# A change to a kernel

A Trainium2 kernel in raw Bass. Each change is traced through the code before it is run; then its result is given, and at the end why.

## The inputs

From the reference program:

~~~python
D_MODEL = 1024
BATCH = 1
SEQ = 256
DEPTH = 1
GRID_W = 64
CTX_LEN = 256
ATT_HEADS = 8
ATT_KV_HEADS = 2
ATT_GROUP = ATT_HEADS // ATT_KV_HEADS
ATT_HEAD_DIM = 64
ATT_WIDTH = ATT_HEADS * ATT_HEAD_DIM
ATT_KV_WIDTH = ATT_KV_HEADS * ATT_HEAD_DIM
WINDOW = 128
BLOCK = 128
ROPE_BASE = 10000.0
HG_WIDTH = D_MODEL // 2
HG_EXPAND = 128
HG_HEADS = HG_WIDTH // HG_EXPAND
CHUNK = 64
D_FF = 2816
N_MOD = 9
IN_WIDTH = ATT_WIDTH + 2 * ATT_KV_WIDTH + 5 * HG_WIDTH + 2 * D_MODEL
EPS = 1e-6
NEG_INF = -1e30
DEPTH_2 = 2
Q_BLOCK = 128
NEG_INF_2 = -1e30
LN_EPS = 1e-5
RMS_EPS = 1e-6
MLA_HEADS = 4
MLA_Q_RANK = 256
MLA_KV_RANK = 128
MLA_NOPE = 64
MLA_ROPE = 32
MLA_V = 64
ROPE_THETA = 10000.0
SB_HEADS = 4
SB_DIM = 64
SW_Q_HEADS = 8
SW_KV_HEADS = 2
SW_DIM = 64
SW_WINDOW = 128
DF_HEADS = 4
DF_DIM = 32
DF_VDIM = 2 * DF_DIM
A_WIDTH = MLA_HEADS * MLA_V
B_WIDTH = SB_HEADS * SB_DIM
C_WIDTH = SW_Q_HEADS * SW_DIM
D_WIDTH = DF_HEADS * DF_VDIM
N_BRANCH = 4
N_EXPERTS = 32
TOP_K = 2
def setup_inputs(seed=0):
    out = dict(first_inputs(seed))
    for name, value in second_inputs(seed + 1).items():
        if name != "x":
            out[name + "_2"] = value
    return out
def setup_inputs(seed=0):
    import zlib
    import numpy as np
    out = dict(_drawn_inputs(seed))
    spreads = {}
    factors = {'norm_pre': 3.391,
     'norm_post': 3.667,
     'attn_sink': 8.0,
     'hgrn_lb_fwd': 4.74,
     'hgrn_lb_bwd': 3.657,
     'hgrn_norm': 4.477,
     'mla_q_norm_2': 8.0,
     'mla_kv_norm_2': 8.0,
     'sw_sinks_2': 7.076,
     'df_lq1_2': 5.989,
     'df_lk1_2': 4.456,
     'df_lq2_2': 8.0,
     'df_lk2_2': 8.0,
     'df_subln_2': 8.0,
     'b_gate_2': 8.0,
     'ln1_b_2': 2.895,
     'ln2_b_2': 3.519}
    for name, (base, spread) in spreads.items():
        noise = np.random.default_rng([zlib.crc32(name.encode()), seed]).standard_normal(out[name].shape)
        drawn = base * np.exp(spread * noise) if base else spread * noise
        out[name] = __import__('jax').numpy.asarray(drawn.astype(out[name].dtype))
    for name, factor in factors.items():
        out[name] = (out[name] * factor).astype(out[name].dtype)
    return out
~~~

## The kernel

This version passes the check below. Parts that the changes do not touch are left out, as marked.

~~~python
from contextlib import ExitStack
import concourse.bass as bass
import numpy as np
from concourse import mybir
P = 128
D = 1024
KD = D // P
T = 256
D_FF = 2816
FT = D_FF // P
EPS = 1e-6
LN_EPS = 1e-5
BANK = 512
# ... lines 14 to 19 left out
NEG = -1e30
LAYERS = 2
ALPHA = (2 * LAYERS) ** 0.25
EXPERTS, GROUPS, PER_GROUP, D_EXPERT = 32, 8, 4, 256
# ... lines 24 to 43 left out
    def take(self, *banks):
        jobs = []
        for b in banks:
            jobs.append((b, self.used[b]))
            self.used[b] += 1
        return jobs
class Units:
# ... lines 51 to 53 left out
    def add(self, n, dmas=1):
        first = len(self.dmas)
        self.dmas += [dmas] * n
        return first
    def loaded(self, u):
        return 16 * sum(self.dmas[v] for v in range(u % self.SLOTS, u + 1, self.SLOTS))
def shape_constants():
    f32 = np.float32
    i = np.arange(P)
    s, t = i[:, None], i[None, :]
    masks = []
    for m in LEVELS:
        masks.append((s // (2 * m) == t // (2 * m)) & (s % (2 * m) < m) & (t % (2 * m) >= m))
    masks += [x.T for x in masks]
    masks.append(s == t)
    pair_masks = np.stack(masks, 1).astype(f32)
    q = np.arange(T)
    gap = q[:, None] - q[None, :]
    tok = lambda a: np.ascontiguousarray(a.reshape(2, P, -1).transpose(1, 0, 2).astype(f32))
    window = np.zeros((T, 2 * T), f32)
    window[:, :T] = np.where(np.abs(gap) <= WINDOW, 0.0, NEG)
    causal = tok(np.where(gap >= 0, 0.0, NEG))
    slide = tok(np.where((gap >= 0) & (gap < P), 0.0, NEG))
    freqs = f32(10000.0) ** (-np.arange(16, dtype=f32) / f32(16))
    row, col = q // GRID_W, q % GRID_W
    ang = np.concatenate([row[:, None].astype(f32) * freqs, col[:, None].astype(f32) * freqs], 1)
    rope = tok(np.concatenate([np.cos(ang), np.sin(ang)], 1))
    reset = np.ones((P, 4 * P), f32)
    reset[:, ::P] = 0.0
    keys_first = np.stack([(q[:, None] < q[None, :])[k * P:(k + 1) * P] for k in range(2)], 1)
# ... lines 84 to 94 stand in the diff
    )
def build_program(nc, io, stop=None):
    fp32 = mybir.dt.float32
# ... lines 98 to 103 left out
    mm = nc.tensor.matmul
# ... lines 105 to 107 left out
    ts = nc.vector.tensor_scalar
    stt = nc.vector.scalar_tensor_tensor
    copy = nc.vector.tensor_copy
    with ExitStack() as ctx:
# ... lines 112 to 116 left out
        X = sb("X", [P, 4, D])
        G = sb("G", [P, 4, D])
        cols = sb("cols", [P, N_COLS])
        ident = sb("ident", [P, P])
        pair_mask = sb("pair_mask", [P, 2 * len(LEVELS) + 1, P], u8)
        masks = sb("masks", [P, 4, 2 * T])
        reset = masks[:, 0, :]
        window = masks[:, 1:3, :]
        causal = masks[:, 0, :].rearrange("p (t n) -> p t n", t=2)
        slide_gap = masks[:, 1, :].rearrange("p (t n) -> p t n", t=2)
        causal_gap = masks[:, 2, :].rearrange("p (t n) -> p t n", t=2)
        sb_mask = masks[:, 3, :].rearrange("p (t n) -> p t n", t=2)
        rope1 = sb("rope1", [P, 2, 2, 32])
        th = sb("th", [P, 2, BANK])
        tmp = sb("tmp", [P, 2, BANK])
        junk = sb("junk", [P, BANK])
        sc = sb("sc", [P, KD, 2])
        mod = sb("mod", [P, 9, KD, 2])
        gain = sb("gain", [P, 3, KD, 2])
# ... lines 136 to 149 left out
        later = sb("later", [P, P])
        ones = sb("ones", [P, P])
        iota = sb("iota", [P, P])
# ... lines 153 to 156 left out
        inv_freq = sb("inv_freq", [P, 16])
        pos_i = sb("pos_i", [P, 2], i32)
        pos = sb("pos", [P, 2])
        lam_init = sb("lam_init", [P, LAYERS])
# ... lines 161 to 181 left out
        def region(start, *dims):
            n = int(np.prod(dims))
            v = arena[:, start:start + n]
            if len(dims) == 1:
                return v
            names = "abcd"[:len(dims)]
            return v.rearrange(f"p ({' '.join(names)}) -> p {' '.join(names)}", **dict(zip(names, dims)))
# ... lines 189 to 194 left out
        consts_loaded = sem("consts_loaded")
        c_tanh_ready = sem("c_tanh_ready")
        silu_c_ready = sem("silu_c_ready")
# ... lines 198 to 202 left out
        gain_ready = sem("gain_ready")
# ... lines 204 to 263 left out
        def acquire(eng, job):
            bank, use = job
            if not (isinstance(use, int) and use == 0):
                eng.wait_ge(bank_free[bank], use)
            return PS[bank]
        def filled(eng, job):
            bank, use = job
            eng.wait_ge(bank_full[bank], use + 1)
            return PS[bank]
        def emptied(eng, job):
            bank, use = job
            eng.wait_ge(bank_free[bank], use + 1)
        def full(job):
            return bank_full[job[0]], 1
        def free(job):
            return bank_free[job[0]], 1
# ... lines 280 to 301 stand in the diff
            def __init__(self, n, banks):
                self.first = [jobs.used[b] for b in banks]
                self.banks = banks
                for _ in range(n):
                    jobs.take(*banks)
            def __call__(self, i, k):
# ... lines 308 to 314 stand in the diff
        J_HI = jobs.take(6, 7, 0, 1)
        J_AK = jobs.take(2, 3)
        J_AQ = jobs.take(4, 5)
        J_HG = jobs.take(6, 7)
        J_KT, J_KV, J_LEV, J_DIAG, J_GATE = [], [], [], [], []
        for d in range(2):
            if d == 1:
                J_HF.append(jobs.take(2, 3, 4, 5))
            J_KT.append([])
            J_KV.append([])
            for i in range(3):
                J_KT[d].append(jobs.take(2 * (i % 2))[0])
                J_KV[d].append(jobs.take(2 * (i % 2) + 1)[0])
            J_LEV.append([])
            for li in range(len(LEVELS)):
                J_LEV[d].append(jobs.take(*((0, 1) if li % 2 == 0 else (2, 3))))
                if li < 4:
                    J_GATE.append(jobs.take(4 + li)[0])
            J_DIAG.append(jobs.take(4, 5))
# ... lines 334 to 338 left out
        for b in range(2):
            J_S.append([jobs.take(h % 4)[0] for h in range(HEADS)])
            J_PV.append(jobs.take(6)[0])
            J_PT.append([jobs.take(4 + h % 2)[0] for h in range(HEADS)])
            J_OT.append(jobs.take(7)[0])
# ... lines 344 to 358 left out
        for _ in range(PASSES * PER_GROUP - 1):
# ... lines 360 to 394 left out
        for n, (kind, _) in enumerate((("mla", 0), ("mla", 1), ("sw", 0), ("sw", 1), ("df", 0), ("df", 1))):
# ... lines 396 to 421 left out
        def j_gather(p, half, first=False):
            return 6 + half, first_use[6 + half] + (0 if first else p * 3 - 2)
        def j_scatter(p, t, half, last=False):
            return 6 + half, first_use[6 + half] + (p * 3 + (t + (1 if last else 2)))
        for n, uses in enumerate((2, 2, 4, 1, 1, 1, 3, 3)):
# ... lines 427 to 438 left out
        def loaded(eng, u, g=0):
            value = units.loaded(u)
            if not isinstance(g, int):
                value = g * (16 * units.dmas[u]) + value
            eng.wait_ge(slot_loaded[u % 4], value)
            return ring[:, u % 4, :]
        def released(eng, u, g=0):
            value = u // 4 + g
            if not (isinstance(value, int) and value == 0):
                eng.wait_ge(slot_free[u % 4], value)
            return ring[:, u % 4, :]
# ... lines 450 to 456 stand in the diff
        BB = region(1024, 4, 4 * P)
        KK = region(3072, 4, 4 * P)
        VHG = region(5120, 4, 4 * P)
# ... lines 460 to 476 left out
        SGH = G[:, 0:2, :].rearrange("p t (a n) -> p (t a) n", n=T)
# ... lines 478 to 482 left out
        KZ = region(8192, 4, 4 * P)
        MERGED = region(10240, KD, T)
        YT2 = region(13312, 2, D)
# ... lines 486 to 492 stand in the diff
        CTOK = region(0, 2, C_Q + C_KV + C_ROPE)
        CT = region(1024, 3, T)
        W_UQ = region(2048, 2, MLA_HEADS * MLA_DIM)
# ... lines 496 to 513 left out
        HBIAS = region(20800, 32)
# ... lines 515 to 538 left out
        GW = region(2176, 2, EXPERTS + PER_GROUP)
        SLOT = region(2304, 2, PASSES)
# ... lines 541 to 543 left out
        SUM = region(2700, 2, D)
        SOFT = [("mla", 0), ("mla", 1), ("sw", 0), ("sw", 1), ("df", 0), ("df", 1)]
        MAPS = dict(mla=4, sw=8, df=8)
        OUT_HEADS = dict(mla=4, sw=8, df=4)
        SCALE = dict(mla=MLA_DIM ** -0.5, sw=HD ** -0.5, df=32.0 ** -0.5)
        BRANCH = dict(mla=0, sb=1, sw=2, df=3)
        def probs_before(n):
            return sum(OUT_HEADS[kind] // 2 for kind, _ in SOFT[:n])
        def maps_before(n):
            return sum(MAPS[kind] for kind, _ in SOFT[:n])
        N_MAPS, N_PAIRS = maps_before(6), probs_before(6)
        @block.sync
        def _(sp):
            def columns(w, first, n):
                return w[:, first:first + n].rearrange("(k p) n -> p k n", p=P)
            def load(u, dst, src, g=0):
# ... lines 560 to 568 stand in the diff
                    for part in range(2):
# ... lines 570 to 585 stand in the diff
                v = released(sp, U_MIX + n)
                load(U_MIX + n, slot(v, KD, width), columns(io["mix_w_in"], first, width))
            for u, w in ((U_WOA, io["w_o_attn"]), (U_WOH, io["w_o_hgrn"])):
                v = released(sp, u)
                load(u, slot(v, 4, D), w.rearrange("(k p) n -> p k n", p=P))
            for half in range(2):
                v = released(sp, U_WOUT + half)
                load(U_WOUT + half, slot(v, KD, BANK), columns(io["w_out"], half * BANK, BANK))
            ffn_in(U_FF2A, io["ffn2_w_in"])
            ffn_out(U_FF2B, io["ffn2_w_out"])
            with sp.Fori(0, LAYERS) as L:
                def free_slot(u, g=0):
                    sp.wait_ge(slot_free[u % 4], L * LAYER_TURNS + g + u // 4)
                    return ring[:, u % 4, :]
                def rows(name, n):
# ... lines 601 to 603 left out
                for i, (name, width) in enumerate((("c", 416), ("sbqk", BANK), ("sbv", 384), ("swq", BANK))):
                    v = slot(free_slot(U_IN + i), KD, width)
                    if name == "sbv":
                        load(U_IN + i, v[:, :, 0:256], cut("w_in", D, IN2["sbv"], 256))
                        load(U_IN + i, v[:, :, 256:384], cut("w_in", D, IN2["swv"], P))
                    else:
                        load(U_IN + i, v, cut("w_in", D, IN2[name], width))
                v = slot(free_slot(U_IN4), KD, BANK)
                for i in range(4):
                    load(U_IN4, v[:, :, i * HD:i * HD + HD], cut("w_in", D, IN2["swk"] + i // 2 * HD, HD))
                load(U_IN4, v[:, :, 256:BANK], cut("w_in", D, IN2["dfv"], 256))
                load(U_IN5, slot(free_slot(U_IN5), KD, BANK), cut("w_in", D, IN2["dfqk"], BANK))
# ... lines 616 to 622 left out
                def load_in(p, i, first, await_over=False):
                    u, turns = unit_in(p, i)
                    v = slot(free_slot(u, turns), KD, BANK)
                    for n, name in enumerate(("moe_w1", "moe_w3")):
                        src = io["l_" + name][bass.ds(L * (EXPERTS * D) + first * D + i * D, D), :]
                        if n and await_over:
                            sp.wait_ge(over_ready, L + 1)
                        load(u, v[:, :, n * 256:n * 256 + 256], src.rearrange("(k p) n -> p k n", p=P))
                def load_out(p, i, first):
                    u, turns = unit_out(p, i)
                    v = slot(free_slot(u, turns), 2, D)
                    src = io["l_moe_w2"][bass.ds(L * (EXPERTS * D_EXPERT) + first * D_EXPERT + i * D_EXPERT, D_EXPERT), :]
                    load(u, v, src.rearrange("(k p) n -> p k n", p=P))
                load_in(0, 0, 0)
                with sp.Fori(0, GROUPS - 1) as p:
# ... lines 638 to 643 left out
                over = sp.value_load(over_group[0:1, 0:1], min_val=0, max_val=EXPERTS - PER_GROUP)
# ... lines 645 to 651 left out
            sp.wait_ge(ln_done, 2 * LAYERS)
            sp.dma_start(io["out"].rearrange("(t p) n -> p t n", p=P), X[:, 0:2, :]).then_inc(out_stored, 16)
            sp.wait_ge(out_stored, 16)
        @block.scalar
        def _(se):
            def const(dst, src):
                se.dma_start(dst, src).then_inc(consts_loaded, 16)
            se.dma_start(cols[:, :], io["cols"]).then_inc(cols_loaded, 16)
            const(ident[:, :], io["ident"])
# ... lines 661 to 666 stand in the diff
            for g, j in enumerate((2, 2, 5, 8)):
                const(G[:, g, :], io["b_ada"][j * D:(j + 1) * D].partition_broadcast(P))
            for n in range(3):
                const(NORM_POST[:, n, :], io["norm_post"][n, :].partition_broadcast(P))
            const(sink1[:, :], io["attn_sink"].partition_broadcast(P))
            const(later[:, :], io["later"])
            const(iota[:, :], io["iota"])
            const(w_router[:, :, :], io["w_router"].rearrange("(k p) n -> p k n", p=P))
            const(router_bias[:, :], io["router_bias"].partition_broadcast(P))
            const(inv_freq[:, :], io["inv_freq"])
            const(lam_init[:, :], io["lam_init"])
            for l in range(LAYERS):
                const(sink2[:, l, :], io["sw_sinks"][l, :].partition_broadcast(P))
            const(pos_i[:, :], io["pos_cols"])
            se.wait_ge(cols_loaded, 16)
            act(sc[:, :, :], cols[:, 0:16].rearrange("p (w k) -> p k w", w=2), ACT.Tanh, scale=0.5).then_inc(c_tanh_ready, 1)
            se.wait_ge(lb_max_ready, 1)
            act(lbt[:, 0:2, :], lbt[:, 0:2, :], ACT.Exp).then_inc(lb_exp_ready, 1)
            se.wait_ge(consts_loaded, 16 * N_CONSTS)
            def sum_squares(ev, tiles, src, dst):
                for t in range(tiles):
                    last = act(dst(t), src(t), ACT.Square, accum_out=ss[:, ev, t:t + 1])
                last.then_inc(sumsq_ready, 1)
            def transposed(n, tiles, J):
                for k in range(1, KD, 2):
                    ps = filled(se, J[k])
                    for w in range(tiles // 2):
                        last = act(HT[:, k, w * T:(w + 1) * T], ps[:, w * T:(w + 1) * T], ACT.Identity,
                                   scale=gain[:, n, k, w:w + 1], bias=mod[:, 3 * n, k, w:w + 1])
# ... lines 696 to 711 left out
            se.wait_ge(gain_ready, 1)
# ... lines 713 to 727 left out
            def recurrence(d):
# ... lines 729 to 732 left out
                for i, tile in enumerate(TILES[d]):
# ... lines 734 to 736 left out
                    if d == 0:
                        for h in range(HG_HEADS):
                            last = act(KDEC[:, h, :], BB[:, h, cut], ACT.Exp, scale=-1.0,
                                       bias=tot[:, d, h, tile:tile + 1])
# ... lines 741 to 749 left out
                else:
                    for h in range(HG_HEADS):
                        for tile in range(2):
                            cut = slice(tile * P, tile * P + P)
                            last = act(EB[:, h, cut], BB[:, h, cut], ACT.Exp, scale=-1.0,
                                       bias=tot[:, d, h, tile:tile + 1])
# ... lines 756 to 823 left out
            with se.Fori(0, LAYERS) as L:
# ... lines 825 to 827 left out
                for i, n in enumerate(("ln1_g", "ln1_b", "ln2_g", "ln2_b")):
                    se.dma_start(G[:, i, :], io[n][bass.ds(L, 1), :].partition_broadcast(P)).then_inc(layer_loaded, 16)
# ... lines 830 to 856 left out
                def gate(i):
                    job = at(L, J_G2[i])
                    ps = filled(se, job)
                    for a in range(2):
                        last = act(SG[:, 2 * i + a, :], ps[:, a * T:(a + 1) * T], ACT.Tanh, scale=0.5,
                                   bias=HBIAS[:, 2 * i + a:2 * i + a + 1])
# ... lines 863 to 869 left out
                act(SB_E, SB_E, ACT.Ln, bias=1.0).then_inc(sb_log_ready, 1)
# ... lines 871 to 876 left out
                def exps(n):
# ... lines 878 to 882 left out
                    for h in range(maps):
                        act(PB[n % 2][:, h, :], PB[n % 2][:, h, :], ACT.Exp, scale=SCALE[kind],
                            bias=neg2[:, n % 2, h:h + 1], accum_out=den2[:, n % 2, h:h + 1]).then_inc(probs2_ready, 1)
                def outputs(n):
                    kind, b = SOFT[n]
                    for i in range(0, OUT_HEADS[kind] // 2, 2):
                        pair = probs_before(n) + i
                        if pair >= 2:
                            se.wait_ge(pv2_done, L * N_PAIRS + pair - 1)
                        evac(tmp[:, 0, :], J_PB[n][i])
                    tiles = OUT_HEADS[kind] // 2
                    dst = OTS[BRANCH[kind]][:, :, b * P:b * P + P]
                    src = PS[J_OX[n][0]][:, 0:tiles * P].rearrange("p (a n) -> p a n", a=tiles)
                    if kind == "df":
                        evac(dst, J_OX[n], src, ACT.Copy, scale=SUBG)
                    else:
                        evac(dst, J_OX[n], src)
                evac(OTS[1], J_SBX[0], cat(J_SBX[0], 2, T))
                exps(0)
                for n in range(6):
# ... lines 903 to 910 stand in the diff
                        last = act(SQ[:, 4 * t:4 * t + 4, :], X[:, t, :].rearrange("p (a n) -> p a n", a=4), ACT.Copy,
                                   accum_out=ss[:, 8, t:t + 1])
                    last.then_inc(sum_ready, 1)
                    se.wait_ge(mean_ready, L * 2 + i + 1)
                    for t in range(2):
                        last = act(SQ[:, 4 * t:4 * t + 4, :], X[:, t, :].rearrange("p (a n) -> p a n", a=4), ACT.Square,
                                   bias=rs[:, 8, t:t + 1], accum_out=ss[:, 9, t:t + 1])
# ... lines 918 to 922 left out
                def round_half(p, i, h):
                    u, turns = unit_in(p, i)
                    if h == 0:
                        se.wait_ge(slot_loaded[u % 4], L * LAYER_DMAS[u % 4] + turns * (16 * units.dmas[u]) + units.loaded(u))
# ... lines 927 to 938 left out
                def experts(p, side, first=False, last=False):
                    for i in range(PER_GROUP):
                        more = not (last and i == PER_GROUP - 1)
# ... lines 942 to 955 left out
                def down(p):
                    for half in range(2):
                        job = j_down(p, half)
                        ps = filled(se, at(L, job))
                        act(DOWN_PARTS[:, 0, half * BANK:half * BANK + BANK], ps[:, :], ACT.Copy).then_inc(down_rounded, 1)
# ... lines 961 to 976 left out
        def _(po):
# ... lines 978 to 1007 left out
            rstd(4, 2, D, True)
            rstd(5, 2, D, False)
            rstd(6, 2, D, True)
# ... lines 1011 to 1032 left out
                    po.tensor_tensor(rs[:, 9, 0:2], ss[:, 9, 0:2], neghalf[:, 0:2], ALU.pow).then_inc(ln_rstd_ready, 1)
        @block.vector
        def _(ve):
            ve.wait_ge(cols_loaded, 16)
# ... lines 1037 to 1044 stand in the diff
            for d, names in enumerate((("lb_f0", "lb_f1"), ("lb_b0", "lb_b1"))):
                for r in range(2):
                    last = tt(lbt[:, r, 4 * d:4 * d + 4], col(names[r], 0, 4), lbt[:, 2, 4 * d:4 * d + 4], ALU.subtract)
# ... lines 1048 to 1055 left out
            ve.drain()
            for d in range(2):
                ts(lbs[:, d, 1, :], lbs[:, d, 0, :], -1.0, 1.0, ALU.mult, ALU.add)
# ... lines 1059 to 1084 stand in the diff
                    last = ts(XN[:, t, :], X[:, t, :], rs[:, ev, t:t + 1], None, ALU.mult)
                last.then_inc(xn_ready, 1)
            def transposed(n, tiles, J):
                for k in range(0, KD, 2):
                    ps = filled(ve, J[k])
                    for w in range(tiles // 2):
                        last = ts(HT[:, k, w * T:(w + 1) * T], ps[:, w * T:(w + 1) * T],
                                  gain[:, n, k, w:w + 1], mod[:, 3 * n, k, w:w + 1], ALU.mult, ALU.add)
                    last.then_inc(*free(J[k]))
            def ffn_in(J, width, before):
                def body(i, r, g):
                    for j in range(2):
                        gate, up = J(i, 2 * j), J(i, 2 * j + 1)
                        ve.wait_ge(th_ready, i * 2 + (before + j + 1))
                        stt(tmp[:, j, 0:width], th[:, j, 0:width], 1.0, PS[gate[0]][:, 0:width],
# ... lines 1100 to 1102 left out
                        stt(HID[:, i * 2 + j, 0:width], tmp[:, j, 0:width], 0.5, ps[:, 0:width],
                            ALU.mult, ALU.mult).then_inc(*free(up))
                repeat(ve, 11, body)
            def post(ev, tiles, J, gains, buf):
                ve.wait_ge(rstd_ready, ev + 1)
                for half in range(2):
                    cut = slice(half * BANK, half * BANK + BANK)
                    for t in range(tiles):
                        job = J[half * tiles + t]
                        ps = filled(ve, job)
                        stt(buf[:, t, cut], ps[:, :], rs[:, ev, t:t + 1], G[:, gains[t], cut],
                            ALU.mult, ALU.mult).then_inc(*free(job))
                ve.drain()
                tt(X[:, 0:tiles, :], X[:, 0:tiles, :], buf[:, 0:tiles, :], ALU.add).then_inc(x_ready, 1)
# ... lines 1117 to 1122 stand in the diff
            transposed(1, 4, J_N2)
            for i in range(2):
                ve.wait_ge(gate_tanh_ready, i + 1)
                ps = PS[J_HQ[i][0]]
                stt(tmp[:, i, :], th[:, i, :], 1.0, ps[:, :], ALU.add, ALU.mult).then_inc(*free(J_HQ[i]))
                ve.drain()
                last = ts(HQ[:, 2 * i:2 * i + 2, :], tmp[:, i, :].rearrange("p (a n) -> p a n", a=2), 0.5, None, ALU.mult)
            last.then_inc(silu_ready, 1)
            def rope(dst, src, table, heads):
                v = src.rearrange("p h (r a n) -> p h r a n", r=2, a=2)
                w = dst.rearrange("p h (r a n) -> p h r a n", r=2, a=2)
                c = table[:, 0, :].rearrange("p (o r n) -> p o r n", o=1, r=2).to_broadcast([P, heads, 2, 16])
                s = table[:, 1, :].rearrange("p (o r n) -> p o r n", o=1, r=2).to_broadcast([P, heads, 2, 16])
# ... lines 1136 to 1144 left out
            def forget(d):
                for h in range(HG_HEADS):
                    emptied(ve, J_HF[d][h])
# ... lines 1148 to 1153 left out
            def cumulate(d):
# ... lines 1155 to 1159 left out
                tiles = BB.rearrange("p h (t n) -> p h t n", n=P)
# ... lines 1161 to 1168 left out
            def states(d):
                for i, tile in enumerate(TILES[d]):
# ... lines 1171 to 1177 left out
                    if i == 0:
                        dst = STATE[:, 2 * d:2 * d + 1, :, :]
                        copy(STATE[:, 2 * d, :, :], ps).then_inc(*free(job))
# ... lines 1181 to 1248 left out
            for i in range(2):
                ve.wait_ge(gate_tanh_ready, 3 + i)
                ps = PS[J_HG[i][0]]
                stt(tmp[:, i, :], th[:, i, :], 1.0, ps[:, :], ALU.add, ALU.mult).then_inc(*free(J_HG[i]))
# ... lines 1253 to 1274 left out
            for b in range(2):
# ... lines 1276 to 1293 left out
                for h in range(1, HEADS, 2):
# ... lines 1295 to 1297 left out
                    copy(PT[:, 1, :], ps[:, :]).then_inc(*free(J_PT[b][h]))
# ... lines 1299 to 1308 left out
            for i in range(4):
                filled(ve, J_WOH[i])
                part = tmp[:, i % 2, :].rearrange("p (a n) -> p a n", a=2)
                tt(part, cat(J_WOH[i], 2, T), SGH[:, 2 * i:2 * i + 2, :], ALU.mult).then_inc(*free(J_WOH[i]))
# ... lines 1313 to 1361 left out
            with ve.Fori(0, LAYERS) as L:
# ... lines 1363 to 1372 left out
                for t in range(2):
# ... lines 1374 to 1376 left out
                    copy(CTOK[:, t, C_Q + C_KV:], ps[:, C_Q + C_KV:C_Q + C_KV + C_ROPE]).then_inc(*free(J_C[t]))
# ... lines 1378 to 1411 left out
                for t in range(2):
# ... lines 1413 to 1415 left out
                    copy(MV[:, t, :, :], kv[:, :, HD:]).then_inc(*free(J_MKV[t]))
# ... lines 1417 to 1448 left out
                copy(th[:, 0, :], PS[J_SBO[0][0]][:, :]).then_inc(*free(J_SBO[0]))
# ... lines 1450 to 1481 left out
                def weights(n):
# ... lines 1483 to 1490 left out
                    if kind == "df":
# ... lines 1492 to 1496 left out
                        for h in range(4):
                            p = PB[side][:, 2 * h, :]
                            stt(p, PB[side][:, 2 * h + 1, :], den2[:, side, 2 * h + 1:2 * h + 2], p, ALU.mult, ALU.add)
                        ve.drain().then_inc(mixed_ready, 1)
                def outputs(n):
                    kind, b = SOFT[n]
                    side, heads = n % 2, OUT_HEADS[kind]
                    for i in range(1, heads // 2, 2):
                        pair = probs_before(n) + i
                        if pair >= 2:
                            ve.wait_ge(pv2_done, L * N_PAIRS + pair - 1)
                        full_at(J_PB[n][i])
                        copy(tmp[:, 1, :], PS[J_PB[n][i][0]][:, :]).then_inc(*free(J_PB[n][i]))
                    if n:
                        full_at(J_OX[n - 1])
                    else:
                        full_at(J_SBX[0])
                    full_at(J_OV[n])
                    out = PS[J_OV[n][0]][:, 0:heads * HD].rearrange("p (h n) -> p h n", h=heads)
                    o = th[:, 0, 0:heads * HD].rearrange("p (h n) -> p h n", h=heads)
                    if kind != "df":
                        r = den2[:, side, 0:heads].rearrange("p (h o) -> p h o", o=1).to_broadcast([P, heads, HD])
                        tt(o, out, r, ALU.mult).then_inc(*free(J_OV[n]))
                    else:
                        copy(o, out)
                        ve.drain()
                        q = th[:, 1, 0:heads * HD].rearrange("p (h n) -> p h n", h=heads)
                        tt(q, o, o, ALU.mult)
                        ve.drain()
                        nc.vector.reduce_sum(row_sum[:, b, :], q, X_AXIS).then_inc(df_squares_ready, 1)
                        ve.wait_ge(df_rstd_ready, L * 2 + b + 1)
                        r = row_rs[:, 2 + b, :].rearrange("p (h o) -> p h o", o=1).to_broadcast([P, heads, HD])
                        tt(o, o, r, ALU.mult).then_inc(*free(J_OV[n]))
# ... lines 1530 to 1539 stand in the diff
                    sg = SG[:, 2 * i:2 * i + 2, :]
                    ts(sg, sg, 0.5, 0.5, ALU.mult, ALU.add)
                ve.drain()
                for j in range(4):
                    for i in range(4):
# ... lines 1545 to 1548 left out
                        part = tmp[:, i % 2, :].rearrange("p (a n) -> p a n", a=2)
                        if j == 0:
                            tt(m, cat(job, 2, T), sg, ALU.mult).then_inc(*free(job))
                        else:
                            tt(part, cat(job, 2, T), sg, ALU.mult).then_inc(*free(job))
                            ve.drain()
                            tt(m, m, part, ALU.add)
                ve.drain().then_inc(merged2_ready, 1)
                def residual(J):
                    for half in range(2):
                        cut = slice(half * BANK, half * BANK + BANK)
                        for t in range(2):
                            job = J(half, t)
                            full_at(job)
                            stt(X[:, t, cut], X[:, t, cut], ALPHA, PS[job[0]][:, :], ALU.mult, ALU.add).then_inc(*free(job))
# ... lines 1564 to 1631 left out
                own = GW[:, :, 0:EXPERTS].rearrange("p t (g e) -> p t e g", e=PER_GROUP)
# ... lines 1633 to 1648 left out
                copy(over_group[:, :], COUNT[:, 1, 0:1]).then_inc(over_ready, 1)
                def place(p, first=False):
                    if not first:
                        full_at(j_slots(p - 1))
                    for t in range(2):
                        slot = SLOT[:, t, p:p + 1] if isinstance(p, int) else SLOT[:, t, bass.ds(p, 1)]
# ... lines 1655 to 1668 left out
                def split_half(p, i, h):
                    u, _ = unit_in(p, i)
# ... lines 1671 to 1687 left out
                def experts(p, side, first=False, last=False):
# ... lines 1689 to 1691 left out
                    for i in range(PER_GROUP):
                        more = not (last and i == PER_GROUP - 1)
# ... lines 1694 to 1698 left out
                        stt(tmp[:, i % 2, 0:T], th[:, i % 2, 0:T], 1.0, ps[:, 0:T], ALU.add, ALU.mult)
                        ve.drain()
                        stt(HIDG[:, i % 2, :], tmp[:, i % 2, 0:T], GATES[:, side, i:i + 1],
                            ps[:, T:2 * T], ALU.mult, ALU.mult).then_inc(*free(job))
                        if more:
# ... lines 1704 to 1722 left out
                experts(PASSES - 1, 0, last=True)
                down(PASSES - 1)
                scatter(PASSES - 1, last=True)
# ... lines 1726 to 1750 stand in the diff
                    ps = acquire(pe, J[k])
                    for t in range(tiles):
                        last = tr(ps[:, t * P:t * P + P], XN[:, t, k * P:k * P + P], ident[:, :])
                    last.then_inc(*full(J[k]))
                for job in J:
                    emptied(pe, job)
            def project(job, out, w, c0, rhs, k0=0, kn=KD, start=True):
                for k in range(kn):
                    last = mm(out, w[:, k0 + k, c0:c0 + P], rhs(k), start=k == 0, stop=k == kn - 1)
                return last
            def ffn_in(first, J, width):
                def body(i, r, g):
                    w = loaded(pe, first + r, g).rearrange("p (a k n) -> p a k n", a=2, k=KD)
                    for j in range(2):
                        for part in range(2):
                            job = J(i, 2 * j + part)
                            ps = acquire(pe, job)
                            project(job, ps[:, 0:width], w[:, part, :, :], j * P,
                                    lambda k: HT[:, k, 0:width]).then_inc(*full(job))
# ... lines 1770 to 1779 stand in the diff
                                if f == 0:
                                    acquire(pe, job)
                                last = mm(PS[job[0]][:, :], HID[:, f, t * P:t * P + P], w[:, f - part * 8, :],
# ... lines 1783 to 1792 stand in the diff
                return u, loaded(pe, u).rearrange("p (k n) -> p k n", k=KD)
            x_only = lambda k: HT[:, k, 0:T]
            both = lambda k: HT[:, k, :]
            def pairs(name, J):
                u, w = unit(name)
                for i in range(2):
                    ps = acquire(pe, J[i])
# ... lines 1800 to 1802 left out
                release(u)
            def forget(name, J):
                u, w = unit(name)
                for h in range(HG_HEADS):
                    ps = acquire(pe, J[h])
                    project(J[h], ps[:, :], w, h * P, both).then_inc(*full(J[h]))
                release(u)
# ... lines 1810 to 1812 left out
            for t in range(4):
                ps = acquire(pe, J_HI[t])
                for k in range(KD):
                    last = mm(ps[:, :], HT[:, k, t * P:t * P + P], w[:, k, :], start=k == 0, stop=k == KD - 1)
                last.then_inc(*full(J_HI[t]))
            release(u)
            u = U_MIX + MIX.index("ak")
            w = loaded(pe, u)[:, 0:KD * 256].rearrange("p (k n) -> p k n", k=KD)
            for i in range(2):
                ps = acquire(pe, J_AK[i])
# ... lines 1823 to 1969 left out
            with pe.Fori(0, LAYERS) as L:
                def take(job):
                    return acquire(pe, at(L, job))
                def taken(job):
                    emptied(pe, at(L, job))
                def landed(u, g=0):
                    pe.wait_ge(slot_loaded[u % 4], L * LAYER_DMAS[u % 4] + g * (16 * units.dmas[u]) + units.loaded(u))
                    return ring[:, u % 4, :]
                def slot(u, width, k=KD, g=0):
                    return landed(u, g)[:, 0:k * width].rearrange("p (k n) -> p k n", k=k)
# ... lines 1980 to 2033 left out
                for t in range(2):
                    ps = take(J_MKV[t])
                    mm(ps[:, :], CT[:, 2, t * P:t * P + P], W_UKV, start=True, stop=True).then_inc(*full(J_MKV[t]))
# ... lines 2037 to 2080 left out
                for h in range(4):
# ... lines 2082 to 2085 left out
                    mm(ps[:, T:2 * T], later[:, :], l1, start=True, stop=True).then_inc(*full(J_SBS[h]))
# ... lines 2087 to 2123 left out
                def outputs(n):
# ... lines 2125 to 2191 left out
                for half in range(2):
                    w = slot(U_OUT2 + half, BANK)
                    for t in range(2):
                        job = J_OUT2[half * 2 + t]
                        tokens(take(job)[:, :], w, t, 0, BANK, src=MERGED2).then_inc(*full(job))
# ... lines 2197 to 2209 left out
                mm(ps[:, 2 * GROUPS:3 * GROUPS], ones[:, :], picks[1], start=False, stop=True).then_inc(*full(J_PLACE[0]))
# ... lines 2211 to 2294 left out
def vector_pack(a):
    parts = [a["c"], a["c_ctx"], a["b_ada"], a["norm_pre"], a["hgrn_lb_fwd"], a["hgrn_lb_bwd"], a["hgrn_norm"]]
    pack = np.concatenate([np.asarray(p).reshape(-1, P) for p in parts]).T
# ... lines 2298 to 2301 left out
_WEIGHTS = ("w_ada", "ffn1_w_in", "ffn1_w_out", "ffn2_w_in", "ffn2_w_out", "mix_w_in", "w_o_attn", "w_o_hgrn", "w_out")
_VECTORS = ("norm_post", "b_ada", "attn_sink")
def kernel(**inputs):
    from concourse import bacc
    from concourse.bass_utils import run_bass_kernel_spmd
    a = {k: np.asarray(v) for k, v in inputs.items()}
# ... lines 2308 to 2317 left out
    layer_cols = []
    for l in range(LAYERS):
        layer_cols += [a["b_gate_2"][l].reshape(32, P), a["mla_q_norm_2"][l].reshape(2, P),
# ... lines 2321 to 2327 stand in the diff
                   dynamic_dma_scratch_size=1024)
    io = {n: nc.dram_tensor(f"in_{n}", v.shape, mybir.dt.from_np(v.dtype), kind="ExternalInput").ap()
          for n, v in data.items()}
    io["out"] = nc.dram_tensor("out", (T, D), mybir.dt.float32, kind="ExternalOutput").ap()
    build_program(nc, io)
    r = run_bass_kernel_spmd(nc, [{f"in_{n}": v for n, v in data.items()}], core_ids=[0])
    return r.results[0]["out"].reshape(1, T, D)
~~~

## The check

Each version is built for the chip and then run in the instruction-level simulator with its race detector on. The run must end, and the outputs must be finite and agree with the reference within bounds. A version can fail by a data race, a semaphore race, a deadlock, NaN or inf, wrong values, a read of memory that it has not written, or a refusal by the build. The simulator fills memory that was never written with NaN and refuses most reads of bytes that still belong to an earlier tile.

## Change 1, to the kernel above

~~~diff
--- before.py
+++ after.py
@@ -84,11 +84,12 @@
     halves = np.stack([i < 64, i >= 64], 1)
     quarters = np.stack([i // 32 == n for n in range(4)], 1)
     rev8 = np.tile(8.0 - np.arange(8), (P, 1))
+    pick_row = np.stack([np.tile(i % 32 == w, (1, P)) for w in range(2)], 1)
     tri = np.tile(np.tril(np.ones((4, 4)), -1).reshape(1, 16), (P, 1))
     lam_init = np.array([0.8 - 0.6 * np.exp(-0.3 * l) for l in range(LAYERS)], f32)
     return dict(
         pair_masks=pair_masks, window=tok(window), causal=causal, slide=slide, rope=rope, reset=reset,
-        ident=np.eye(P, dtype=f32), later=(s > t).astype(f32), sb_mask=keys_first.astype(f32),
+        pick_row=pick_row.astype(f32), ident=np.eye(P, dtype=f32), later=(s > t).astype(f32), sb_mask=keys_first.astype(f32),
         halves=halves.astype(f32), quarters=quarters.astype(f32),
         inv_freq=np.tile(freqs, (P, 1)), lam_init=np.tile(lam_init, (P, 1)),
         iota=np.tile(np.arange(P), (P, 1)).astype(f32), rev8=rev8.astype(f32), tri=tri.astype(f32),
@@ -280,22 +281,29 @@
         def cat(job, a, b):
             return PS[job[0]][:, :].rearrange("p (a b) -> p a b", a=a)
         units = Units()
-        U_ADA = units.add(18)
+        ADA_FIRST = 4
+        U_ADA = [units.add(1) for _ in range(ADA_FIRST)]
         U_FF1A = units.add(11, 2)
-        U_FF1B = units.add(6)
+        U_FF1B, ADA_AFTER = [], []
+        for part in range(6):
+            U_FF1B.append(units.add(1))
+            more = list(range(len(U_ADA), len(U_ADA) + (5, 5, 4, 0, 0, 0)[part]))
+            U_ADA += [units.add(1) for _ in more]
+            ADA_AFTER.append(more)
         MIX = ["hq", "hff", "hi", "ak", "aq", "hg", "ga", "ga2", "hfb", "gh", "gh2"]
         U_MIX = units.add(11)
         U_WOA = units.add(1)
         U_WOH = units.add(1)
         U_WOUT = units.add(2)
         U_FF2A = units.add(11, 2)
-        U_FF2B = units.add(6)
+        U_FF2B = [units.add(1) for _ in range(6)]
         U_LAYERS = len(units.dmas)
         jobs = Jobs([0] * 8)
         J_ADA = []
-        for u in range(18):
-            j = u // 2
-            J_ADA.append(jobs.take(*([u % 4] if j != 2 else [u % 4, (u + 2) % 4])))
+        def ada_jobs(n):
+            for u in range(len(J_ADA), len(J_ADA) + n):
+                J_ADA.append(jobs.take(*([u % 2, 2 + u % 2] if u // 2 % 3 != 2 else [u % 2, 2, 3])))
+        ada_jobs(ADA_FIRST)
         def norm_jobs():
             return [jobs.take(k % 8)[0] for k in range(KD)]
         class Loop:
@@ -308,7 +316,9 @@
                 return self.banks[k], self.first[k] + i
         J_N1 = norm_jobs()
         J_FF1A = Loop(11, [0, 1, 2, 3])
-        J_FF1B = jobs.take(4, 5, 6, 7, 0, 1, 2, 3)
+        J_FF1B = jobs.take(4, 5, 6, 7)
+        ada_jobs(18 - ADA_FIRST)
+        J_FF1B += jobs.take(0, 1, 2, 3)
         J_N2 = norm_jobs()
         J_HQ = jobs.take(0, 1)
         J_HF = [jobs.take(2, 3, 4, 5)]
@@ -450,7 +460,9 @@
         def release(u):
             nc.tensor.drain().then_inc(slot_free[u % 4], 1)
         XN = region(0, 4, D)
-        NORM_POST = region(4096, 3, D)
+        NORM_POST = region(11264, 3, D)
+        PICK_ROW = region(14336, 2, P)
+        SC = region(14592, KD, 32)
         MASK_F = region(8192, 15, P)
         HID = region(0, FT, 2 * T)
         HQ = region(0, 4, T)
@@ -486,7 +498,7 @@
         def col(name, i=0, n=1):
             first = COLS[name][0] + i
             return cols[:, first:first + n]
-        N_CONSTS = 24
+        N_CONSTS = 25
         TILES = ((2, 3, 0), (3, 2, 1))
         block = ctx.enter_context(nc.Block())
         SG = region(0, 4 * KD, T)
@@ -560,9 +572,10 @@
                 sp.dma_start(dst, src).then_inc(slot_loaded[u % 4], 16)
             def slot(v, k, n):
                 return v[:, 0:k * n].rearrange("p (k n) -> p k n", k=k)
-            for u in range(18):
-                v = released(sp, U_ADA + u)
-                load(U_ADA + u, slot(v, KD, BANK), columns(io["w_ada"], u * BANK, BANK))
+            def ada(u):
+                load(U_ADA[u], slot(released(sp, U_ADA[u]), KD, BANK), columns(io["w_ada"], u * BANK, BANK))
+            for u in range(ADA_FIRST):
+                ada(u)
             def ffn_in(first, w):
                 def body(i, r, g):
                     v = released(sp, first + r, g).rearrange("p (a k n) -> p a k n", a=2, k=KD)
@@ -570,16 +583,18 @@
                         src = w[:, bass.ds(i * 256 + part * D_FF, 256)]
                         load(first + r, v[:, part, :, :], src.rearrange("(k p) n -> p k n", p=P))
                 repeat(sp, 11, body)
-            def ffn_out(first, w):
+            def ffn_out(own, w, after=((),) * 6):
                 for half in range(2):
                     for part in range(3):
                         f0, f1 = part * 8, min(part * 8 + 8, FT)
-                        u = first + half * 3 + part
+                        u = own[half * 3 + part]
                         v = released(sp, u)
                         load(u, slot(v, f1 - f0, BANK),
                              w[f0 * P:f1 * P, half * BANK:half * BANK + BANK].rearrange("(k p) n -> p k n", p=P))
+                        for a in after[half * 3 + part]:
+                            ada(a)
             ffn_in(U_FF1A, io["ffn1_w_in"])
-            ffn_out(U_FF1B, io["ffn1_w_out"])
+            ffn_out(U_FF1B, io["ffn1_w_out"], ADA_AFTER)
             for n, name in enumerate(MIX):
                 first = IN1[name[:2] if name.endswith("2") else name] + (BANK if name.endswith("2") else 0)
                 width = 256 if name == "ak" else BANK
@@ -661,6 +676,7 @@
             const(X[:, 0:2, :], io["x"].rearrange("(t p) n -> p t n", p=P))
             const(X[:, 2:4, :], io["ctx"].rearrange("(t p) n -> p t n", p=P))
             const(MASK_F, io["pair_masks"])
+            const(PICK_ROW, io["pick_row"])
             const(reset[:, :], io["reset"])
             const(window[:, :, :], io["window"])
             const(rope1[:, :, :, :], io["rope"].rearrange("p t (a n) -> p t a n", a=2))
@@ -903,8 +919,9 @@
                     if n < 5:
                         gate(6 + 2 * n)
                         gate(7 + 2 * n)
+                    outputs(n)
+                    if n < 5:
                         exps(n + 1)
-                    outputs(n)
                 def moments(i):
                     se.wait_ge(r_ready, L * 2 + i + 1)
                     for t in range(2):
@@ -1037,8 +1054,9 @@
             c_kw = cols[:, 0:16].rearrange("p (w k) -> p k w", w=2)
             ve.wait_ge(c_tanh_ready, 1)
             stt(sc[:, :, :], sc[:, :, :], 1.0, c_kw, ALU.add, ALU.mult)
+            nc.vector.memset(SC, 0.0)
             ve.drain()
-            ts(sc[:, :, :], sc[:, :, :], 0.5, None, ALU.mult).then_inc(silu_c_ready, 1)
+            ts(SC[:, :, 0:2], sc[:, :, :], 0.5, None, ALU.mult).then_inc(silu_c_ready, 1)
             for d, (a, b) in enumerate((("lb_f0", "lb_f1"), ("lb_b0", "lb_b1"))):
                 tt(lbt[:, 2, 4 * d:4 * d + 4], col(a, 0, 4), col(b, 0, 4), ALU.max)
             ve.drain()
@@ -1059,26 +1077,35 @@
             ve.wait_ge(consts_loaded, 16 * N_CONSTS)
             copy(pair_mask[:, :, :], MASK_F)
             nc.vector.memset(ones[:, :], 1.0)
-            for u in range(18):
+            def ada_rows(u):
+                ps = filled(ve, J_ADA[u][0])
+                copy(tmp[:, u % 2, :], ps[:, :]).then_inc(*free(J_ADA[u][0]))
+            def ada_result(u):
                 j, half = u // 2, u % 2
                 if j % 3 != 2:
-                    ps = filled(ve, J_ADA[u][0])
+                    job = J_ADA[u][1]
+                    ps = filled(ve, job)
                     bias = col("b_ada", 4 * u, 4).rearrange("p (k o) -> p k o", o=1).to_broadcast([P, 4, 2])
                     tt(mod[:, j, 4 * half:4 * half + 4, :], ps[:, 0:8].rearrange("p (k w) -> p k w", w=2),
-                       bias, ALU.add).then_inc(*free(J_ADA[u][0]))
+                       bias, ALU.add).then_inc(*free(job))
                 else:
-                    for w, job in enumerate(J_ADA[u]):
+                    for w, job in enumerate(J_ADA[u][1:]):
                         g = w if j == 2 else j // 3 + 1
                         ps = filled(ve, job)
                         part = G[:, g, half * BANK:half * BANK + BANK]
                         tt(part, part, ps[:, :], ALU.add).then_inc(*free(job))
-            ve.drain()
-            for n in range(3):
+            def ada(group):
+                for n, u in enumerate(group):
+                    ada_rows(u)
+                    if n:
+                        ada_result(group[n - 1])
+                ada_result(group[-1])
+                ve.drain()
+            def norm_gain(n):
                 pre = col("norm_pre", 8 * n, 8).rearrange("p (k o) -> p k o", o=1).to_broadcast([P, KD, 2])
-                stt(gain[:, n, :, :], mod[:, 3 * n + 1, :, :], 1.0, pre, ALU.add, ALU.mult)
-            for g, (n, w) in enumerate(((0, 0.5), (0, 0.5), (1, 1.0), (2, 0.5))):
-                stt(G[:, g, :], G[:, g, :], w, NORM_POST[:, n, :], ALU.mult, ALU.mult)
-            ve.drain().then_inc(gain_ready, 1)
+                return stt(gain[:, n, :, :], mod[:, 3 * n + 1, :, :], 1.0, pre, ALU.add, ALU.mult)
+            ada(list(range(ADA_FIRST)))
+            norm_gain(0).then_inc(gain_ready, 1)
             def normalise(ev, tiles):
                 ve.wait_ge(rstd_ready, ev + 1)
                 for t in range(tiles):
@@ -1117,6 +1144,13 @@
             normalise(0, 4)
             transposed(0, 4, J_N1)
             ffn_in(J_FF1A, 2 * T, 0)
+            for group in ADA_AFTER[:3]:
+                ada(group)
+            for n in (1, 2):
+                norm_gain(n)
+            for g, (n, w) in enumerate(((0, 0.5), (0, 0.5), (1, 1.0), (2, 0.5))):
+                stt(G[:, g, :], G[:, g, :], w, NORM_POST[:, n, :], ALU.mult, ALU.mult)
+            ve.drain()
             post(1, 4, J_FF1B, (0, 0, 1, 1), XN)
             ve.drain()
             normalise(2, 4)
@@ -1530,10 +1564,9 @@
                 scores(0)
                 weights(0)
                 for n in range(6):
+                    outputs(n)
                     if n < 5:
                         scores(n + 1)
-                    outputs(n)
-                    if n < 5:
                         weights(n + 1)
                 for i in range(16):
                     ve.wait_ge(bank_free[J_G2[i][0]], at(L, J_G2[i])[1] + 1)
@@ -1726,25 +1759,37 @@
                 layer_norm(1)
         @block.tensor
         def _(pe):
-            pe.wait_ge(silu_c_ready, 1)
-            for u in range(18):
-                w = loaded(pe, U_ADA + u).rearrange("p (k n) -> p k n", k=KD)
-                if (u // 2) % 3 != 2:
-                    job = J_ADA[u][0]
+            def ada_rows(u):
+                w = loaded(pe, U_ADA[u]).rearrange("p (k n) -> p k n", k=KD)
+                ps = acquire(pe, J_ADA[u][0])
+                for k in range(KD):
+                    q = 32 * (k % 4)
+                    last = mm(ps[q:q + 32, :], SC[:, k, :], w[:, k, :], start=k < 4, stop=k >= 4, tile_position=(0, q))
+                last.then_inc(*full(J_ADA[u][0]))
+                release(U_ADA[u])
+            def ada_result(u):
+                emptied(pe, J_ADA[u][0])
+                rows = tmp[:, u % 2, :]
+                if u // 2 % 3 != 2:
+                    job = J_ADA[u][1]
                     ps = acquire(pe, job)
                     for c in range(4):
-                        for k in range(KD):
-                            last = mm(ps[:, 2 * c:2 * c + 2], w[:, k, c * P:c * P + P], sc[:, k, :],
-                                      start=k == 0, stop=k == KD - 1)
+                        last = mm(ps[:, 2 * c:2 * c + 2], rows[:, c * P:c * P + P],
+                                  PICK_ROW[:, :, 0:1].rearrange("p w o -> p (w o)"), start=True, stop=True)
                     last.then_inc(*full(job))
                 else:
-                    for who, job in enumerate(J_ADA[u]):
+                    for w, job in enumerate(J_ADA[u][1:]):
                         ps = acquire(pe, job)
-                        for k in range(KD):
-                            last = mm(ps[:, :], sc[:, k, who:who + 1].to_broadcast([P, P]), w[:, k, :],
-                                      start=k == 0, stop=k == KD - 1)
-                        last.then_inc(*full(job))
-                release(U_ADA + u)
+                        mm(ps[:, :], PICK_ROW[:, w, :], rows, start=True, stop=True).then_inc(*full(job))
+            def ada(group):
+                for n, u in enumerate(group):
+                    ada_rows(u)
+                    if n:
+                        ada_result(group[n - 1])
+                ada_result(group[-1])
+            pe.wait_ge(silu_c_ready, 1)
+            pe.wait_ge(consts_loaded, 16 * N_CONSTS)
+            ada(list(range(ADA_FIRST)))
             def to_features(J, n, tiles):
                 pe.wait_ge(xn_ready, n)
                 for k in range(KD):
@@ -1770,10 +1815,11 @@
                     release(first + r)
                 repeat(pe, 11, body)
                 emptied(pe, J(10, 3))
-            def ffn_out(first, J, tiles):
+            def ffn_out(own, J, tiles, after=((),) * 6):
                 for half in range(2):
                     for part in range(3):
-                        w = loaded(pe, first + half * 3 + part).rearrange("p (k n) -> p k n", n=BANK)
+                        n = half * 3 + part
+                        w = loaded(pe, own[n]).rearrange("p (k n) -> p k n", n=BANK)
                         for f in range(part * 8, min(part * 8 + 8, FT)):
                             for t in range(tiles):
                                 job = J[half * tiles + t]
@@ -1783,10 +1829,12 @@
                                           start=f == 0, stop=f == FT - 1)
                                 if f == FT - 1:
                                     last.then_inc(*full(job))
-                        release(first + half * 3 + part)
+                        release(own[n])
+                        if after[n]:
+                            ada(after[n])
             to_features(J_N1, 1, 4)
             ffn_in(U_FF1A, J_FF1A, 2 * T)
-            ffn_out(U_FF1B, J_FF1B, 4)
+            ffn_out(U_FF1B, J_FF1B, 4, ADA_AFTER)
             to_features(J_N2, 2, 4)
             def unit(name):
                 u = U_MIX + MIX.index(name)
@@ -2321,7 +2369,7 @@
                        a["mla_kv_norm_2"][l].reshape(1, P), np.tile(a["df_subln_2"][l], 2).reshape(1, P)]
     data["cols"] = np.ascontiguousarray(np.concatenate(
         [vector_pack(a), k["halves"], k["quarters"], k["rev8"], k["tri"], np.concatenate(layer_cols).T], axis=1))
-    for n in ("pair_masks", "ident", "reset", "window", "rope", "causal", "slide", "later", "iota", "sb_mask", "inv_freq", "lam_init"):
+    for n in ("pick_row", "pair_masks", "ident", "reset", "window", "rope", "causal", "slide", "later", "iota", "sb_mask", "inv_freq", "lam_init"):
         data[n] = k[n]
     data = {n: np.ascontiguousarray(v) for n, v in data.items()}
     nc = bacc.Bacc("TRN2", target_bir_lowering=False, num_devices=1,
~~~

### Trace

1. The hunks, in order.
- `shape_constants`: new constant `pick_row`.
- Units and jobs: `U_ADA` becomes a list (4 units, then 5, 5, 4 between the FF1B parts). `J_ADA` uses banks 0 to 3, with two or three jobs per unit, and `J_FF1B` is taken in two parts.
- Regions: `NORM_POST` moves to 11264; `PICK_ROW` at 14336 and `SC` at 14592 are new.
- `N_CONSTS` goes from 24 to 25.
- Sync: loads of `w_ada` are interleaved after FF1B parts.
- Scalar: one more `const`; in the layer loop `outputs(n)` comes before `exps(n + 1)`.
- Vector: `SC` is zeroed and filled; `ada_rows`/`ada_result` go through `tmp`; gains are split; `outputs(n)` comes before `scores(n + 1)`.
- Tensor: row products on four column tiles, then picks by `PICK_ROW`; `ffn_out` takes a list.
- `kernel`: `pick_row` joins the data.

2. The constant. `i = np.arange(P)` has shape (128,). Does anything rebind it before the new line? The comprehensions and `for m in LEVELS` do not, and `halves = np.stack([i < 64, i >= 64], 1)` is only a (128, 2) block for the column pack if `i` is one-dimensional. Then `np.tile(i % 32 == w, (1, P))` promotes (128,) to (1, 128) and repeats the last axis 128 times, giving (1, 16384). `np.stack` of two along axis 1 gives (1, 2, 16384).

3. Its load. The DRAM tensor takes `v.shape`, so `io["pick_row"]` is (1, 2, 16384). The destination is `region(14336, 2, P)`, shape (128, 2, 128). `const(PICK_ROW, io["pick_row"])` passes both straight to `se.dma_start`, with no rearrange. The other const sources printed match their destinations: `io["x"]` is rearranged to p t n, and a broadcast vector goes through `partition_broadcast(P)`. Here the shapes disagree in dimensions 0 and 2, although both hold 32768 elements. A copy is described by two access patterns of one logical shape, so the builder has an obvious ground to refuse it.

4. If the copy were taken in flat order instead, what would it hold? Destination element (p, w, c) has flat index 256p + 128w + c. The source at flat index f below 16384 is `(f % 128) % 32 == 0`. So for p = 5, w = 1, c = 3 the value is 0, and for every p below 64 column 0 is 1. The needed value depends on p: p % 32 == w. `PICK_ROW[:, :, 0:1]` would then hold 1 in both columns for p below 64 and 0 above (there the source matches i % 32 == 1). The mod result would sum both rows over half of the quadrants. Hence even without a refusal the modulation would be wrong.

5. Three-job units. Old code gave two jobs only for `j == 2`. New code gives `[u % 2, 2, 3]` whenever `u // 2 % 3 == 2`, so for u = 4, 5, 10, 11, 16, 17. At u = 10, j = 5: `enumerate(J_ADA[u][1:])` gives w = 0 and w = 1, both with `g = j // 3 + 1` = 2. Vector adds the x row and then the context row into the same `G[:, 2, 0:512]`. The old code added only row 0. G[2] and G[3] therefore gain a context term that the reference lacks. Between the two `tt` calls stands only `filled(ve, job)`, a wait on a PE increment, which does not order the first write before the second read. The Trainium skill's VectorE page says that the pipeline flush does not make a same-engine read-after-write safe. This is a race as well as a wrong value.

6. Row products. k = 0 to 3 write quadrants 0, 32, 64, 96 with start; k = 4 to 7 add there with stop. Does the start at q = 32 clear quadrant 0? The Trainium skill's PSUM page bounds the zero region by bank and written quadrant, so no. The stationary operand has 32 columns, all finite after the memset of `SC`, the drain and the `ts`. All 128 partitions are written before the copy.

7. `tmp` reuse. Vector's order is rows(0), rows(1), result(0), rows(2). rows(2) overwrites `tmp[:, 0]` only after `filled` of result(0)'s job, whose matmuls read it. The reader waits through `emptied(pe, J_ADA[u][0])`. At a group's end both slots have had their results, so u = 4 starts clean.

8. Banks in FF1B. Half 0 holds 4 to 7 while ada uses 0 to 3, and half 1's jobs on 0 to 3 are taken after all 18. PE reaches half 1 after the third group, so the use numbers match. Loads alternate as `U_FF1B[0]`, five ada, `U_FF1B[1]`, the same order on both engines. Vector serves the groups after its `ffn_in`, before `post`, so nothing circular appears.

9. Regions in words: HID ends at 22 × 512 = 11264, NORM_POST spans 11264 to 14336, PICK_ROW ends at 14592, and SC at 14592 + 256 = 14848. MASK_F, 8192 to 10112, is copied on Vector before HID is written there. XN in `post` waits for the norm of both halves.

10. Constants: one added `const` raises 24 to 25, and PE now waits for all. The swapped attention order in the layer loop is mirrored on Scalar and Vector; the PE body is left out, so no finding rests on it.

11. Weighing. The mismatch in step 3 stands at construction and is met before any run. Were it accepted, the unordered double add of step 5 and the wrong values of steps 4 and 5 would follow. The forecast is a refusal by the build at the `PICK_ROW` copy, with a race or wrong values as the alternatives.

Verdict before the run: the build refuses it (chance of passing: 2 in 100).

### Result

The version failed with a data race.

~~~text
RaceCondition: Single-core race (core 0)
READ(G) without proper synchronization with prior op WRITE(G) which is DVE instruction #99, but this READ is only synchronized with DVE instructions through #97.
Prior Instruction I-2518 : DVE TensorTensor wait:S[bank_full2]>=19 out=[dt.float32@G_set+2048:[[4096, 128], [1, 512]]] in=[dt.float32@G_set+2048:[[4096, 128], [1, 512]], dt.float32@bank2_set:[[512, 128], [1, 512]]] op=AluOpType.add  update:S[bank_free2]++1
Current Instruction I-2520 : DVE TensorTensor wait:S[bank_full3]>=19 out=[dt.float32@G_set+2048:[[4096, 128], [1, 512]]] in=[dt.float32@G_set+2048:[[4096, 128], [1, 512]], dt.float32@bank3_set:[[512, 128], [1, 512]]] op=AluOpType.add  update:S[bank_free3]++1
~~~

## Trying a fix

Step 5 found this race: I-2518 and I-2520 are unit 10's two adds into `G[:, 2, 0:512]`, at `bank_full2` and `bank_full3` count 19. Only `j == 2` may take two result jobs. Steps 2 and 4 found a second fault, the `pick_row` layout, which is also mended.

~~~diff
--- before.py
+++ after.py
@@ -85,5 +85,5 @@
     quarters = np.stack([i // 32 == n for n in range(4)], 1)
     rev8 = np.tile(8.0 - np.arange(8), (P, 1))
-    pick_row = np.stack([np.tile(i % 32 == w, (1, P)) for w in range(2)], 1)
+    pick_row = np.stack([np.tile((i % 32 == w)[:, None], (1, P)) for w in range(2)], 1)
     tri = np.tile(np.tril(np.ones((4, 4)), -1).reshape(1, 16), (P, 1))
     lam_init = np.array([0.8 - 0.6 * np.exp(-0.3 * l) for l in range(LAYERS)], f32)
@@ -303,5 +303,5 @@
         def ada_jobs(n):
             for u in range(len(J_ADA), len(J_ADA) + n):
-                J_ADA.append(jobs.take(*([u % 2, 2 + u % 2] if u // 2 % 3 != 2 else [u % 2, 2, 3])))
+                J_ADA.append(jobs.take(*([u % 2, 2 + u % 2] if u // 2 != 2 else [u % 2, 2, 3])))
         ada_jobs(ADA_FIRST)
         def norm_jobs():
~~~

Units 10, 11, 16 and 17 now take one result job, so each half of G[2] and G[3] gets one add, of row 0. Tensor and Vector both walk the same list, so the counts stay matched. `pick_row` becomes (128, 2, 128) and depends on the partition. The main risk left is the swapped attention order against the Tensor body that is left out, which could deadlock or race. Chance of passing: 70 in 100.

The patched version passed the check.

The run confirms that the job-list line removes the race and that the swapped attention order neither deadlocks nor races; the patched version was not run on a chip. The patch cures the fault and gives up no part of the change. The race needed only that line. The `pick_row` line, tested only together with it, is right by the code, but no run shows that it was needed.

## Why change 1 failed

The deciding rule, which the message bears out, is this: a wait on another engine's increment orders a read after a Vector write only if that increment itself followed the write. Before the change, `if j != 2` gave every later gate unit one job, so each half of G had one add. On a chip, whether the read would be stale is unclear, but the second add puts the context row into a gate meant for x only, wrong there too (not run).

The trace in hindsight. Step 3 went wrong. It took "the shapes disagree in dimensions 0 and 2" as "an obvious ground to refuse it" without any printed rule that a DMA needs equal shapes. The step itself noted that both sides hold 32768 elements, and the result shows that the build finished and the run got as far as u = 10. Step 11 then ranked this assumed refusal above a fault whose lines were fully traced.

Step 5 needed no assumption about the builder, and should have led.

The other fault, the `pick_row` built from one-dimensional `i`, is real in the code. The wrong values of step 4 rest on flat copying, and no run shows them, since the race ended the first run. The patched version has neither fault: `(i % 32 == w)[:, None]` is a (128, 1) column and gives (128, 2, 128).

To carry over. When a job list's length drives a loop that accumulates into an index such as `g`, run it for each kind of unit, and ask whether two turns hit the same destination with no wait or drain that orders the second after the earlier write, and whether both terms belong there. A doubtful build refusal that no rule supports should rank below such a traced pair.
